# A change to a kernel

A Trainium2 kernel in raw Bass. Each change is traced through the code before it is run; then its result is given, and at the end why.

## The inputs

From the reference program:

~~~python
D_MODEL = 1024
BATCH = 1
SEQ = 256
DEPTH = 2
CHUNK = 64
HEAD_DIM = 64
D_POOL = D_MODEL // 4
POOL_WINDOWS = (2, 4, 8, 16)
N_POOL_GROUPS = len(POOL_WINDOWS)
POOL_GROUP = D_POOL // N_POOL_GROUPS
D_CHUNK = 3 * D_MODEL // 8
N_CHUNK_HEADS = D_CHUNK // HEAD_DIM
LEFT_CHUNKS = 8
BAND = (LEFT_CHUNKS + 1) * CHUNK
REL_CLIP = 128
D_SB = D_MODEL - D_POOL - D_CHUNK
N_SB_HEADS = D_SB // HEAD_DIM
SB_BLOCK = 128
D_IN = D_POOL + 3 * D_CHUNK + 3 * D_SB
D_FF = ((8 * D_MODEL // 3 + 127) // 128) * 128
N_EXPERTS = 8
TOP_K = 2
D_FF_EXPERT = D_FF
N_DENSE = (DEPTH + 1) // 2
N_MOE = DEPTH // 2
ALPHA = (2.0 * DEPTH) ** 0.25
BETA = (8.0 * DEPTH) ** -0.25
LN_EPS = 1e-5
RMS_EPS = 1e-6
NEG_INF = -1e30
GRID_W = 64
BLOCK = 128
NA_HEADS = 8
NA_ROW_K = 8
NA_COL_K = 16
SW_Q_HEADS = 8
SW_KV_HEADS = 2
SW_WINDOW = 128
DIFF_HEADS = 4
N_BRANCH = 3
BRANCH_W = 512
D_FF_2 = 2816
ROPE_THETA = 10000.0
EPS = 1e-6
NEG = -1e30
A_W = NA_HEADS * HEAD_DIM
B_QW = SW_Q_HEADS * HEAD_DIM
def setup_inputs(seed=0):
    out = dict(first_inputs(seed))
    for name, value in second_inputs(seed + 1).items():
        if name != "x":
            out[name + "_2"] = value
    return out
def setup_inputs(seed=0):
    import zlib
    import numpy as np
    out = dict(_drawn_inputs(seed))
    spreads = {}
    factors = {'pool_scale': 3.155, 'sw_sink_2': 8.0, 'diff_lambda_k1_2': 4.998, 'ffn2_post_g_2': 2.706}
    for name, (base, spread) in spreads.items():
        noise = np.random.default_rng([zlib.crc32(name.encode()), seed]).standard_normal(out[name].shape)
        drawn = base * np.exp(spread * noise) if base else spread * noise
        out[name] = __import__('jax').numpy.asarray(drawn.astype(out[name].dtype))
    for name, factor in factors.items():
        out[name] = (out[name] * factor).astype(out[name].dtype)
    return out
~~~

## The kernel

This version passes the check below. Parts that the changes do not touch are left out, as marked.

~~~python
import math
from contextlib import ExitStack
import numpy as np
import concourse.bass as bass
from concourse import mybir
F32 = mybir.dt.float32
F32R = mybir.dt.float32r
I32 = mybir.dt.int32
U32 = mybir.dt.uint32
BF16 = mybir.dt.bfloat16
ALU = mybir.AluOpType
ACT = mybir.ActivationFunctionType
AX_X = mybir.AxisListType.X
P = 128
D = 1024
S = 256
TT = S // P
KD = D // P
HD = 64
N_LAYERS = 2
FF = 2816
FCH = 256
N_FCH = FF // FCH
N_EXPERTS = 8
# ... lines 25 to 32 left out
D_IN = 2560
# ... lines 34 to 38 left out
RMS_EPS = 1e-6
# ... lines 40 to 100 left out
class Chunk:
    def __init__(self, half, rest):
        self.half, self.rest = half, rest
    def at(self, base):
        return self.half * 2 + (self.rest + base)
    def turns(self, first):
        return self.half + (self.rest // 2 + first)
    def next(self, n=1):
        return Chunk(self.half, self.rest + n)
# ... lines 110 to 115 left out
def program(nc, a, out):
    with ExitStack() as ctx:
        def sb(name, shape, dt=F32):
            return ctx.enter_context(nc.sbuf_tensor(name, shape, dt))
        def sem(name):
            return ctx.enter_context(nc.semaphore(name))
# ... lines 122 to 130 left out
        rows = sb("rows", [P, TT, D_IN])
        raw_a = sb("raw_a", [P, 2, 4096])
        hi_a = sb("hi_a", [P, 2, 4096], F32R)
        lo_a = sb("lo_a", [P, 2, 4096], F32R)
        with nc.sbuf_tensor("mixb", [P, TT, 3072], F32) as mixb:
            pass
        with nc.sbuf_tensor("lo_b", [P, 2, 2048], F32R) as lo_b:
            pass
# ... lines 139 to 146 stand in the diff
        vec = sb("vec", [P, 2, D])
        qkT = sb("qkT", [P, 2, 512])
        with nc.sbuf_tensor("raw_c", [P, 2048], F32) as raw_c:
            pass
        sc = sb("sc", [P, 2, TT, S])
        pT = sb("pT", [P, 2, TT, S])
        bias = sb("bias", [P, 2, TT, S])
        mask = sb("mask", [P, TT, S])
        ident = sb("ident", [P, P])
        rope = sb("rope", [P, 2, TT, HD])
        pre_g = sb("pre_g", [P, 3 * N_LAYERS * KD])
        stat = sb("stat", [P, 256])
# ... lines 159 to 166 left out
        ss = stat[:, 0:8]
# ... lines 168 to 172 left out
        pre_rstd = stat[:, 152:154]
# ... lines 174 to 177 left out
        esink = stat[:, 48:56].rearrange("p (s t) -> p s t", t=TT)
        rsum = stat[:, 56:64].rearrange("p (s t) -> p s t", t=TT)
        logit = stat[:, 64:80].rearrange("p (t e) -> p t e", t=TT)
        top = stat[:, 80:82]
        rank = stat[:, 208:224].rearrange("p (t e) -> p t e", t=TT)
        gates = stat[:, 104:120].rearrange("p (t e) -> p t e", t=TT)
        gsum = stat[:, 120:122]
# ... lines 185 to 190 stand in the diff
        slot_of = stat[:, 176:192].rearrange("p (t e) -> p t e", t=TT)
        most = stat[:, 192:193]
# ... lines 193 to 195 left out
        before_op = bias[:, 0, 0, P:2 * P]
        any_op = bias[:, 0, 1, 0:P]
# ... lines 198 to 203 stand in the diff
        def places(which):
            return tp[:, which // 2, 8 * which:8 * which + 8]
        def pick(odd):
            return (hT_hi, hT_lo)[odd][:, 2, :]
        def put(odd):
            return (hT_hi, hT_lo)[odd][:, 3, :]
        acc = ctx.enter_context(nc.psum_tensor("acc", [P, 4, 512], F32))
        pp = ctx.enter_context(nc.psum_tensor("pp", [P, TT, 512], F32))
        tp = ctx.enter_context(nc.psum_tensor("tp", [P, 2, 512], F32))
# ... lines 213 to 236 left out
        s_blo = sem("s_blo")
        s_bused = sem("s_bused")
# ... lines 239 to 244 stand in the diff
        s_gained = sem("s_gained")
        s_thi = sem("s_thi")
        s_tlo = sem("s_tlo")
# ... lines 248 to 254 left out
        s_pre = sem("s_pre")
# ... lines 256 to 333 left out
        block = ctx.enter_context(nc.Block())
# ... lines 335 to 505 left out
        def _(pe):
# ... lines 507 to 536 left out
                    turn_tile(0, src, n["rows"] + 1, n["g"], n["lo"])
# ... lines 538 to 557 left out
            def products(out_ap, ks, ts, wh, wl):
                ks = list(ks)
                if n["fresh"]:
# ... lines 561 to 571 left out
                    ks = ks[4:]
# ... lines 573 to 588 left out
            def wait_pp():
                if n["ppa"]:
                    pe.wait_ge(s_ppa, n["ppa"])
                if n["ppv"]:
                    pe.wait_ge(s_ppv, n["ppv"])
            def turn_ahead(g, lo):
                turn_tile(0, x, n["rows"] + 1, g, lo)
                n["ahead"] = 1
            def project_out(width, chunks):
                pe.wait_ge(s_accfree, n["acc"]) if n["acc"] else None
                for j in range(chunks):
                    slot = take_a()
                    wh = hi_a[:, slot, 0:KD * width].rearrange("p (k n) -> p k n", k=KD)
                    wl = lo_a[:, slot, 0:KD * width].rearrange("p (k n) -> p k n", k=KD)
                    for tt in range(TT):
                        wait_tile(tt)
                        for h in range(width // 512):
                            cs = slice(h * 512, (h + 1) * 512)
                            ks, ts = list(range(KD)), slice(tt * P, (tt + 1) * P)
                            if tt == 1 and j + 1 == chunks:
# ... lines 609 to 611 left out
                                ks = ks[6:]
# ... lines 613 to 629 left out
            def gather(e, count):
                turn_pick(e, count)
                one_hot, bank = pick(e.odd), 2 * e.odd
                for k in range(KD):
                    ks = slice(k * P, (k + 1) * P)
# ... lines 635 to 643 left out
            def scatter(tt, bank, odd, halves=(0, 1)):
                lhs = put(odd)[:, tt * P:(tt + 1) * P]
                for h in halves:
                    cs = slice(512 * h, 512 * (h + 1))
                    for part, src in enumerate((y_hi, y_lo)):
# ... lines 649 to 657 stand in the diff
                    wl = lo_a[:, slot, :].rearrange("p (g k n) -> p g k n", g=2, k=KD)
                    pe.wait_ge(s_ahi, a0 + 1)
                    wait_pp()
                    for h in range(2):
                        pe.wait_ge((s_ghifront, s_ghi)[h], 1)
                        for k in range(4 * h, 4 * h + 4):
                            nc.tensor.matmul(pp[:, 0, :], uT_hi[:, k, 0:P], wh[:, :, k, :], start=(k == 0), stop=False,
                                             skip_group_check=True)
                    for h in range(2):
                        pe.wait_ge((s_glofront, s_glo)[h], 1)
                        for k in range(4 * h, 4 * h + 4):
                            nc.tensor.matmul(pp[:, 0, :], uT_lo[:, k, 0:P], wh[:, :, k, :], start=False, stop=False,
                                             skip_group_check=True)
# ... lines 671 to 674 left out
                    mm.then_inc(s_pp, TT)
                def gate_up(c, e, j):
                    if sparse and isinstance(j, int) and j == 0 and is_first(e):
# ... lines 678 to 680 left out
                    pe.wait_ge(s_alo, c.at(a0 + 1))
                    opening = experts == 1 and isinstance(j, int) and j == 1
                    if c.rest == 0:
# ... lines 684 to 696 stand in the diff
                                      lambda k: wh[:, :, k, :], lambda k: wl[:, :, k, :])
                        mm.then_inc(s_pp, TT // tiles)
                def turn(c):
                    bank = (g0 + c.rest) % 2
                    pe.wait_ge(s_ppv, c.half * 4 + (2 * c.rest + 2 + ppv0))
                    pe.wait_ge(s_tlo, c.at(lo0 - 1))
# ... lines 703 to 709 stand in the diff
                    pe.wait_ge(s_blo, c.at(b0 + 1))
                    pe.wait_ge(s_tlo, c.at(lo0 + 1))
                def part(c, kk, tt, e, j, halves=(0, 1)):
                    slot = (b0 - 1 + c.rest) % 2
                    first = isinstance(j, int) and j == 0 and kk == 0 and (sparse or is_first(e))
                    last = isinstance(j, int) and j == N_FCH - 1 and kk == 1 and (sparse or experts == 1 or is_last(e))
                    bank = 2 * e.odd if sparse else 2 * tt
                    hb = hi_c if slot and not sparse or is_last_rows(e, j) and sparse else hi_b
                    k, ts = (slot, slice(kk * P, (kk + 1) * P)) if sparse else (2 * slot + kk,
                                                                                slice(tt * P, (tt + 1) * P))
                    for h in halves:
                        cs = slice(kk * 1024 + h * 512, kk * 1024 + (h + 1) * 512)
                        mm = split3(acc[:, bank + h, :], hT_hi[:, k, ts], hT_lo[:, k, ts], hb[:, cs],
                                    lo_b[:, slot, cs], first, last)
                    return mm
# ... lines 725 to 730 left out
                def head():
                    gate_up(Chunk(0, 0), Expert(0, 0), 0)
                    if experts > 1:
                        turn(Chunk(0, 0))
                def side_b(c, e, j):
                    if not sparse and isinstance(j, int) and j == 0 and is_first(e):
# ... lines 737 to 746 stand in the diff
                        part(c, 0, 0, e, j)
                        turn(c.next())
# ... lines 749 to 754 stand in the diff
                    if j == 1 and not is_last(e):
                        turn_pick(Expert(None, 1 - e.odd), e.index + 2)
# ... lines 757 to 765 left out
                def tail(c, e, j):
# ... lines 767 to 782 left out
                    for tt in range(TT):
                        if experts == 1 and tt == 1:
                            part(Chunk(c.half, c.rest - 1), 1, 1, e, j - 1).then_inc(s_bused, 1)
                        for h in range(2):
# ... lines 787 to 806 stand in the diff
                maps = MAPS[kind]
                items = maps // 2 if kind == "diff" else maps
                per = maps // items
                vw = 128 if kind == "diff" else HD
                m0, i0, tq0 = n["map"], n["item"], n["qkT"]
# ... lines 812 to 821 left out
                def qk(m):
                    M = m0 + m
# ... lines 824 to 914 left out
            slot = [0]
# ... lines 916 to 921 stand in the diff
                    for _ in range(count):
# ... lines 923 to 929 left out
                        if what == "out":
                            bank, ks, cs = half, range(4), slice(512 * half, 512 * half + 512)
                            pe.wait_ge(s_tlo, turned[tt])
                        else:
                            bank, ks, cs = tt, range(4 * half, 4 * half + 4), slice(0, width)
                            wait_tile(tt)
                        if (what == "out" or half == 0) and fill_free[bank] is not None:
                            pe.wait_ge(*fill_free[bank])
                        depth = 4 if what == "out" else KD
                        wh = hi_a[:, slot[0], 0:depth * width].rearrange("p (k n) -> p k n", k=depth)
                        wl = lo_a[:, slot[0], 0:depth * width].rearrange("p (k n) -> p k n", k=depth)
# ... lines 941 to 960 left out
                def turn(src, c0, tt):
                    n["lo"] += 1
                    group([(kk * P, src[:, tt, c0 + kk * P:c0 + (kk + 1) * P]) for kk in range(4)],
                          (s_tlo, n["lo"]), 0)
                    n["g"] += 1
                    turned[tt] = n["lo"]
# ... lines 967 to 1104 left out
                def turn(tt, k0, bank):
                    n["rows"] += 1
                    n["lo"] += 1
                    n["g"] += 1
                    turned[tt, k0] = n["lo"]
                    pe.wait_ge(s_rows, n["rows"])
                    src = [t[:, tt, (k0 + kk) * P:(k0 + kk + 1) * P] for kk in range(4)]
                    if bank is not None:
                        group([(kk * P, src[kk]) for kk in range(4)], (s_tlo, n["lo"]), bank)
                        return
                    pe.wait_ge(*fill_free[0])
                    for kk in range(4):
                        mm = nc.tensor.transpose(pp[:, 0, kk * P:(kk + 1) * P], src[kk], ident[:, :])
                    mm.then_inc(s_tps, 1)
                    fill_free[0] = (s_tlo, n["lo"])
# ... lines 1120 to 1254 left out
            for i in range(N_LAYERS):
                transpose_rows(x, at=6, idle=0 if i else 8)
                first_mixer(i)
                transpose_rows(x, at=KD if i else 6, idle=16 if i else 4)
# ... lines 1259 to 1261 left out
                else:
                    ffn(1)
            for l in range(N_LAYERS):
# ... lines 1265 to 1275 stand in the diff
            landed = [-16, -16]
            n["b"], n["bu"] = 1, 2
            landed_b = [0, 0]
            def hi_chunk_a(freed=None):
# ... lines 1280 to 1284 left out
                nc.scalar.activation(hi_a[:, slot, :], raw_a[:, slot, :], ACT.Copy).then_inc(s_ahi, 1)
                n["a"] += 1
            def hi_tile(tt, gained=False):
                for g in range(2):
# ... lines 1289 to 1293 left out
                    else:
                        act.wait_ge(s_tps, n["g"])
                        src = tp[:, (n["g"] - 1) % 2, :]
                    nc.scalar.activation(uT_hi[:, 4 * g:4 * g + 4, tt * P:(tt + 1) * P],
                                         src.rearrange("p (k s) -> p k s", k=4), ACT.Copy).then_inc(s_thi, 1)
            def hi_turned(tt):
                n["g"] += 1
                act.wait_ge(s_tps, n["g"])
                nc.scalar.activation(hT_hi[:, :, tt * P:(tt + 1) * P], tp[:, 0, :].rearrange("p (k s) -> p k s", k=4),
                                     ACT.Copy).then_inc(s_thi, 1)
# ... lines 1304 to 1329 left out
            def gathered_opening():
# ... lines 1331 to 1335 left out
                nc.scalar.activation(put(0), pp[:, 1, 0:S], ACT.Copy)
            def split_y(odd):
                nc.scalar.activation(y_hi[:, :].rearrange("p (h c) -> p h c", h=2), acc[:, 2 * odd:2 * odd + 2, :],
                                     ACT.Copy).then_inc(s_yhi, 1)
            def split_y_half(odd, h):
                nc.scalar.activation(y_hi[:, 512 * h:512 * h + 512], acc[:, 2 * odd + h, :], ACT.Copy) \
                  .then_inc(s_yhi, 1)
# ... lines 1343 to 1348 stand in the diff
                    if final and isinstance(c.half, int) and c.at(0) >= last - 1:
                        return
                    slot = (a1 + c.rest) % 2
                    if part == 0:
                        act.wait_ge(s_al[slot], c.turns(0) * 32 + (base[slot] + 32))
# ... lines 1354 to 1371 stand in the diff
                        act.wait_ge(s_bl[slot], c.turns(0) * 16 + (base_b[slot] + 16))
                    else:
                        act.wait_ge(s_blast, 16)
                    nc.scalar.activation(dst[:, :], raw_b[:, slot, :] if src is None else src, ACT.Copy) \
                      .then_inc(s_bhi, 1)
                def last_rows(c):
                    act.wait_ge(s_bused, c.at(bu0 - 1))
                    hi_rows(c, hi_c if (b0 - 1 + c.rest) % 2 else hi_b)
                def down_side(c, src=None):
                    slot = (b0 - 1 + c.rest) % 2
                    hi_hidden(c)
                    act.wait_ge(s_bused, c.at(bu0 if sparse else bu0 - 1))
                    hi_rows(c, hi_c if slot and not sparse else hi_b, src)
                def head():
                    if sparse:
                        nc.scalar.activation(stat[:, 146:147], zcol, ACT.Silu)
                    if scaled:
                        n["pre"] += 1
                        act.wait_ge(s_pre, n["pre"])
                    body(Chunk(0, 0), Expert(0, 0), None)
                def body(c, e, j):
# ... lines 1393 to 1405 left out
                    if experts == 1 and isinstance(j, int) and j == N_FCH - 1:
# ... lines 1407 to 1409 left out
                        hi_hidden(c)
# ... lines 1411 to 1416 stand in the diff
                    if sparse and isinstance(j, int) and j == 0:
                        act.wait_ge(s_bused, c.at(bu0))
                        split_y(1 - e.odd)
                    if sparse and isinstance(j, int) and j == 4 and not is_last(e):
# ... lines 1421 to 1432 left out
                        landed_b[(b0 - 1 + c) % 2] += 16
# ... lines 1434 to 1441 stand in the diff
                    for d in src.shape[1:]:
# ... lines 1443 to 1449 left out
                    if n["ss"]:
                        act.wait_ge(s_ss, n["ss"])
# ... lines 1452 to 1454 left out
            def soft_exp(m, kind):
                M = n["m0"] + m
# ... lines 1457 to 1471 left out
            def sb_sigmoids(m):
                M = n["m0"] + m
# ... lines 1474 to 1477 left out
            def attend(kind, between, behind, item, turned=None):
# ... lines 1479 to 1482 left out
                def pair():
                    n["g"] += 1
                    act.wait_ge(s_tps, n["g"])
                    nc.scalar.activation(qkT[:, n["qkT"] % 2, :], tp[:, 0, :], ACT.Copy).then_inc(s_qkT, 1)
# ... lines 1487 to 1774 left out
        def _(dve):
            n = Tally()
            def link(ins):
                n["dve"] += 1
                ins.then_inc(s_dve, 1)
                dve.wait_ge(s_dve, n["dve"])
# ... lines 1781 to 1797 left out
            def lo_tile(tt, gained=False):
                for g in range(2):
# ... lines 1800 to 1803 left out
                    ks, ts = slice(4 * g, 4 * g + 4), slice(tt * P, (tt + 1) * P)
# ... lines 1805 to 1814 left out
            def lo_halves(size=4096, parts=(0, 1)):
# ... lines 1816 to 1819 left out
                for part in parts:
                    dve.wait_ge(*((s_ahalf, n["half"]), (s_ahi, n["a"]))[part])
                    cs = slice(part * size // 2, (part + 1) * size // 2)
                    ins = nc.vector.tensor_tensor(lo_a[:, slot, cs], raw_a[:, slot, cs],
                                                  hi_a[:, slot, cs].bitcast(F32), ALU.subtract)
                    if part:
                        ins.then_inc(s_alo, 1)
# ... lines 1827 to 1834 left out
            def wait_pre():
                n["pre"] += 1
                dve.wait_ge(s_pre, n["pre"])
            def write_pick(e, count):
                for tt in range(TT):
                    ins = nc.vector.tensor_scalar(pick(e.odd)[:, tt * P:(tt + 1) * P], slot_ids,
                                                  slot_of[:, tt, bass.ds(count, 1)], None, ALU.is_equal)
                ins.then_inc(s_pick, 1)
# ... lines 1843 to 1862 left out
            def split_y(odd, count):
                dve.wait_ge(s_yhi, count)
                nc.vector.tensor_tensor(y_lo[:, :].rearrange("p (h c) -> p h c", h=2), acc[:, 2 * odd:2 * odd + 2, :],
                                        y_hi[:, :].rearrange("p (h c) -> p h c", h=2).bitcast(F32),
                                        ALU.subtract).then_inc(s_ylo, 1)
            def split_y_half(odd, count, h):
                dve.wait_ge(s_yhi, count)
                cs = slice(512 * h, 512 * h + 512)
                nc.vector.tensor_tensor(y_lo[:, cs], acc[:, 2 * odd + h, :], y_hi[:, cs].bitcast(F32), ALU.subtract) \
                  .then_inc(s_ylo, 1)
            def merge(tt, bank, e):
                dve.wait_ge(s_merged, e * 2 + 1)
                o = merged[:, tt, :].rearrange("p (h c) -> p h c", h=2)
                nc.vector.scalar_tensor_tensor(out=o, in0=acc[:, bank:bank + 2, :],
                                               scalar=gates[:, tt, bass.ds(e, 1)], in1=o, op0=ALU.mult,
# ... lines 1878 to 1886 stand in the diff
                def lo_next(c, part):
                    if final and isinstance(c.half, int) and c.at(0) >= N_FCH - 2:
                        return
                    slot = (a1 + c.rest) % 2
                    dve.wait_ge((s_ahalf, s_ahi)[part], c.at((half0, a1)[part] + 1))
                    cs = slice(part * 2048, (part + 1) * 2048)
                    ins = nc.vector.tensor_tensor(lo_a[:, slot, cs], raw_a[:, slot, cs],
# ... lines 1894 to 1907 stand in the diff
                                                                 scalar=gates[:, tt, bass.ds(e.index, 1)],
                                                                 in1=u, op0=ALU.mult, op1=ALU.mult)
                        ins.then_inc(s_ppv, TT // tiles)
# ... lines 1911 to 1919 stand in the diff
                    dve.wait_ge(s_bhi, c.at(b0 + 1))
# ... lines 1921 to 1923 left out
                    if own:
                        dve.wait_ge(s_bused, c.at(bu0 - 1))
                        src = raw_c[:, :]
                    nc.vector.tensor_tensor(lo_b[:, slot, :], src, hb[:, :].bitcast(F32),
                                            ALU.subtract).then_inc(s_blo, 1)
# ... lines 1929 to 1981 left out
                n["a"] += k
# ... lines 1983 to 1989 stand in the diff
                return rest
            def norm_sum(tt, sparse=False, factor=ALPHA):
                bank = 2 - 2 * tt if sparse else 2 * tt
                for h in range(2):
                    dve.wait_ge((s_accfront, s_acc)[h][tt], n["acc"])
                    o, y = x[:, tt, 512 * h:512 * h + 512], acc[:, bank + h, :]
                    total = (sm, smb)[h][:, tt:tt + 1]
                    if sparse:
                        ins = nc.vector.scalar_tensor_tensor(out=o, in0=y, scalar=gates[:, tt, N_EXPERTS - 1:N_EXPERTS],
                                                             in1=o, op0=ALU.mult, op1=ALU.add, accum_out=total)
                    else:
                        ins = nc.vector.scalar_tensor_tensor(out=o, in0=o, scalar=factor, in1=y, op0=ALU.mult,
                                                             op1=ALU.add, accum_out=total)
                link(ins)
                nc.vector.tensor_scalar(nmean[:, tt:tt + 1], sm[:, tt:tt + 1], smb[:, tt:tt + 1], -1.0 / D * D ** -0.5,
                                        ALU.add, ALU.mult).then_inc(s_nmean, 1)
# ... lines 2006 to 2044 left out
            def post_front(tt, slot):
                for h in range(2):
# ... lines 2047 to 2049 left out
                    ins = nc.vector.tensor_tensor(merged[:, tt, cs], acc[:, 2 * tt + h, :], vec[:, slot, cs], ALU.mult)
# ... lines 2051 to 2074 left out
            def attend(kind, dst, ahead, item, done=None, opening=None, early=None):
# ... lines 2076 to 2080 left out
                def scores(m):
                    M = m0 + m
# ... lines 2083 to 2121 left out
                def stick(m):
                    M = m0 + m
# ... lines 2124 to 2134 left out
                def combine(it):
                    M = m0 + 2 * it
# ... lines 2137 to 2151 left out
                def output(it):
                    I, M = i0 + it, m0 + it
# ... lines 2154 to 2405 left out
                def turn(which):
                    dve.wait_ge(s_fea, evicted[which][0])
                    dve.wait_ge(s_fev, evicted[which][1])
                    rotate(projected(which)[1], 2 if which == "kb" else 8, which == "qb")
# ... lines 2410 to 2619 left out
        def _(g):
            n = Tally()
            def link(ins):
                n["pool"] += 1
                ins.then_inc(s_pool, 1)
                g.wait_ge(s_pool, n["pool"])
# ... lines 2626 to 2634 left out
            def root(count, c0, c1, eps, signalled):
                n["ss"] += count
                if count:
                    g.wait_ge(s_ss, n["ss"])
                dst = pre_rstd if signalled is s_pre else rstd[:, c0:c1]
                link(nc.gpsimd.tensor_scalar(ss[:, c0:c1], ss[:, c0:c1], eps, None, ALU.add))
                nc.gpsimd.tensor_tensor(dst, ss[:, c0:c1], half_pow[:, c0:c1], ALU.pow).then_inc(signalled, 1)
# ... lines 2642 to 2674 left out
            def layer_norm():
                for tt in range(TT):
# ... lines 2677 to 2693 stand in the diff
                    g.dma_start(x_rows[tt * P:(tt + 1) * P, :], x[:, tt, :]).then_inc(s_xstored, 16)
                g.wait_ge(s_xstored, 16 * TT)
                for e in range(1, N_EXPERTS):
# ... lines 2697 to 2699 left out
                    g.indirect_dma_start(out=picked[:, :], out_offset=None, in_=x_rows,
                                         in_offset=bass.IndirectOffsetOnAxis(ap=token_at[:, 0:1], axis=0),
                                         bounds_check=S - 1, oob_is_err=False).then_inc(s_picked, 16)
# ... lines 2703 to 2709 left out
            def rotate(c0):
                for tt in range(TT):
                    v = mixb[:, tt, c0:c0 + 512].rearrange("p (h d) -> p h d", d=HD)
                    w = t[:, tt, 0:512].rearrange("p (h d) -> p h d", d=HD)
                    for half in range(2):
                        o = slice(32 * half, 32 * half + 32)
                        i_ = slice(32 - 32 * half, 64 - 32 * half)
                        ins = nc.gpsimd.tensor_tensor(w[:, :, o], v[:, :, i_],
# ... lines 2718 to 2734 left out
            for i in range(N_LAYERS):
# ... lines 2736 to 2754 left out
                    nc.gpsimd.memset(merged[:, :, :], 0.0).then_inc(s_merged, 1)
                layer_norm()
# ... lines 2757 to 2763 stand in the diff
                g.dma_start(sink[:, :], row_bcast(a["sw_sink_2"][l])).then_inc(s_lam, 16)
                load_mask(2)
# ... lines 2766 to 2779 left out
                store_bias(NA_HEADS - 1)
                for slot in range(2):
# ... lines 2782 to 2788 stand in the diff
                     .then_inc(s_biasl[slot], 16)
# ... lines 2790 to 2804 left out
                root(0, 0, 6, RMS_EPS / (1.0 - lam_init) ** 2, s_rstd)
                n["sum"] += 1
                g.wait_ge(s_sum, n["sum"])
                root(0, 6, 8, RMS_EPS / (1.0 - lam_init) ** 2, s_rstd)
# ... lines 2809 to 2818 stand in the diff
def by_chunk(w, widths):
    *lead, rows, _ = w.shape
    v = np.moveaxis(w.reshape(*lead, rows // P, P, -1), -3, -2)
    parts = np.split(v, np.cumsum(widths)[:-1], axis=-1)
    return np.ascontiguousarray(np.concatenate([p.reshape(*lead, P, -1) for p in parts], axis=-1))
def gate_and_up(gate, up):
# ... lines 2825 to 2834 left out
def laid_out(inputs):
    w = {k: np.asarray(v) for k, v in inputs.items()}
    out = {name: np.ascontiguousarray(w[name]) for name in NAMES}
    pre = np.stack([w["ffn1_pre_g_2"], w["mix_pre_g_2"], w["ffn2_pre_g_2"]], axis=1)
# ... lines 2839 to 2871 left out
~~~

## The check

Each version is built for the chip and then run in the instruction-level simulator with its race detector on. The run must end, and the outputs must be finite and agree with the reference within bounds. A version can fail by a data race, a semaphore race, a deadlock, NaN or inf, wrong values, a read of memory that it has not written, or a refusal by the build. The simulator fills memory that was never written with NaN and refuses most reads of bytes that still belong to an earlier tile.

## Change 1, to the kernel above

~~~diff
--- before.py
+++ after.py
@@ -139,8 +139,8 @@
         raw_b = sb("raw_b", [P, 2, 2048])
         hi_b = sb("hi_b", [P, 2048], F32R)
         x = sb("x", [P, TT, D])
-        uT_hi = sb("uT_hi", [P, KD, S], F32R)
-        uT_lo = sb("uT_lo", [P, KD, S], F32R)
+        uT = sb("uT", [P, 2, KD, S], F32R)
+        uT_hi, uT_lo = uT[:, 0, :, :], uT[:, 1, :, :]
         hT_hi = sb("hT_hi", [P, 4, S], F32R)
         hT_lo = sb("hT_lo", [P, 4, S], F32R)
         merged = sb("merged", [P, TT, D])
@@ -185,6 +185,7 @@
         lam_s = stat[:, 124:126]
         lam_e = stat[:, 126:128]
         nlam = stat[:, 128:129]
+        post_eps = stat[:, 224:226]
         nsink = stat[:, 136:144]
         zcol = stat[:, 144:145]
         chosen = stat[:, 160:176].rearrange("p (t e) -> p t e", t=TT)
@@ -198,6 +199,9 @@
         token_ids = bias[:, 1, 0, :]
         token_sum = stat[:, 194:195]
         hi_c = x_hi[:, :, :].rearrange("p t d -> p (t d)")
+        by_token = qkT[:, 0, 0:S]
+        def block_bank(block, g):
+            return (pp[:, 1 - g, :] if block else tp[:, g, :])
         def centred(tt):
             return rows[:, 0, 512 + D * tt:512 + D * (tt + 1)]
         sums = rows[0:64, :, 0:512]
@@ -239,6 +243,10 @@
         s_pp = sem("s_pp")
         s_ppa = sem("s_ppa")
         s_ppv = sem("s_ppv")
+        s_gate = sem("s_gate")
+        s_low = sem("s_low")
+        s_gsum = sem("s_gsum")
+        s_bytoken = sem("s_bytoken")
         s_acc = [sem("s_acc0"), sem("s_acc1")]
         s_accfree = sem("s_accfree")
         s_tps = sem("s_tps")
@@ -649,9 +657,36 @@
                         mm = nc.tensor.matmul(acc[:, bank + h, :], lhs, src[:, cs], start=(part == 0),
                                               stop=(part == 1), skip_group_check=True)
                 return mm
-            def ffn(experts, sparse=False, ahead=False):
+            def ffn(experts, sparse=False, ahead=False, scaled=False):
                 a0, b0, g0, lo0, ppv0 = n["a"], n["b"], n["g"], n["lo"], n["ppv"]
                 tiles = 1 if sparse else TT
+                dense = experts == 1
+                turns = 1 + scaled if dense else experts * N_FCH
+                if scaled:
+                    n["pre"] += 1
+                def turn_factors():
+                    pe.wait_ge(s_pre, n["pre"])
+                    for tt in range(TT):
+                        mm = nc.tensor.transpose(pp[:, 0, tt * P:(tt + 1) * P],
+                                                 pre_rstd[:, tt:tt + 1].to_broadcast([P, P]), ident[:, :])
+                    mm.then_inc(s_tps, 1)
+                def gate_up_blocks(slot, opening):
+                    wh = hi_a[:, slot, :].rearrange("p (g k n) -> p g k n", g=2, k=KD)
+                    wl = lo_a[:, slot, :].rearrange("p (g k n) -> p g k n", g=2, k=KD)
+                    for block in range(2):
+                        if opening and block == 1:
+                            turn(Chunk(0, 0))
+                        ws = slice(block * P, (block + 1) * P)
+                        for g in range(2):
+                            if opening and block and g:
+                                pe.wait_ge(s_tlo, lo0 + 1)
+                            bank = block_bank(block, g)
+                            for k in range(KD):
+                                nc.tensor.matmul(bank.rearrange("p (c s) -> p c s", c=2), wh[:, g, k, ws], uT[:, :, k, :],
+                                                 start=(k == 0), stop=False, skip_group_check=True)
+                                mm = nc.tensor.matmul(bank[:, 0:S], wl[:, g, k, ws], uT_hi[:, k, :], start=False,
+                                                      stop=(k == KD - 1), skip_group_check=True)
+                            mm.then_inc((s_gate, s_pp)[g], 1)
                 def gate_up_gathered():
                     slot = a0 % 2
                     wh = hi_a[:, slot, :].rearrange("p (g k n) -> p g k n", g=2, k=KD)
@@ -684,13 +719,16 @@
                         wait_pp()
                     else:
                         pe.wait_ge(s_ppv, c.half * 4 + (2 * c.rest - opening + ppv0))
+                    if dense and not (isinstance(j, int) and j == 0):
+                        if opening and scaled:
+                            turn_factors()
+                        gate_up_blocks(slot, opening)
+                        return
                     if sparse and isinstance(j, int) and j == 0:
                         pe.wait_ge(s_glo, e.index + 1)
                     wh = hi_a[:, slot, :].rearrange("p (g k n) -> p g k n", g=2, k=KD)
                     wl = lo_a[:, slot, :].rearrange("p (g k n) -> p g k n", g=2, k=KD)
                     for tt in range(tiles):
-                        if opening and tt == 1:
-                            turn(Chunk(c.half, c.rest - 1))
                         wait_tile(tt)
                         tile = e.odd if sparse else tt
                         mm = products(pp[:, tt, :], range(KD), slice(tile * P, (tile + 1) * P),
@@ -703,7 +741,7 @@
                     for kk in range(2):
                         for tt in range(tiles):
                             at = (kk * tiles + tt) * P
-                            mm = nc.tensor.transpose(tp[:, bank, at:at + P],
+                            mm = nc.tensor.transpose((pp[:, 0, :] if dense else tp[:, bank, :])[:, at:at + P],
                                                      rows[:, tt, FCH + kk * P:FCH + (kk + 1) * P], ident[:, :])
                     mm.then_inc(s_tps, 1)
                 def enter(c):
@@ -737,10 +775,8 @@
                         pe.wait_ge(s_accfree, n["acc"])
                     if experts == 1 and isinstance(j, int) and j == N_FCH - 2:
                         enter(c)
-                        part(c, 0, 0, e, j)
-                        turn(c.next())
-                        part(c, 0, 1, e, j)
-                        part(c, 1, 0, e, j)
+                        for kk, tt in ((0, 0), (0, 1), (1, 0)):
+                            part(c, kk, tt, e, j)
                         return
                     if sparse and is_last(e) and isinstance(j, int) and j == N_FCH - 2:
                         enter(c)
@@ -749,6 +785,8 @@
                         part(c, 1, 0, e, j).then_inc(s_bused, 1)
                         return
                     down(c, e, j).then_inc(s_bused, 1)
+                    if dense:
+                        return
                     turn(c.next())
                     if not sparse or not isinstance(j, int):
                         return
@@ -787,20 +825,20 @@
                             part(c, 0, tt, e, j, (h,))
                             if ahead and tt == 1 and h == 1:
                                 bank_free[0] = bank_free[1] = (s_tlo, lo0 + experts * N_FCH)
-                                turn_ahead(g0 + experts * N_FCH, lo0 + experts * N_FCH)
+                                turn_ahead(g0 + turns, lo0 + experts * N_FCH)
                             part(c, 1, tt, e, j, (h,)).then_inc((s_accfront, s_acc)[h][tt], 1)
                 ffn_walk(pe, experts, gate_up, side_b, head, tail)
                 k = experts * N_FCH
                 n["a"] += k
                 n["b"] += k
-                n["g"] += k
+                n["g"] += turns
                 n["lo"] += k
                 n["pp"] += 2 * k
                 n["ppa"] += 2 * k
                 n["ppv"] += 2 * k
                 if not ahead:
                     bank_free[0] = bank_free[1] = (s_tlo, n["lo"])
-                pp_free[:] = [(s_ppv, n["ppv"] - 1), (s_ppv, n["ppv"])]
+                pp_free[:] = [(s_ppv, n["ppv"] - (not dense)), (s_ppv, n["ppv"])]
                 n["acc"] += 1
             def attend(kind, src, between, behind, item):
                 q0, k0, v0 = MIX_AT[kind]
@@ -916,6 +954,7 @@
             fill_free = [None, None]
             def mixer():
                 n["unit"] = 0
+                n["pre"] += 1
                 fill_free[:] = pp_free
                 turned, evicted = {}, {}
                 def units(count):
@@ -1265,11 +1304,11 @@
                 if l == 0:
                     spin(40, pp[:, 1, 0:P])
                 transpose_rows(x, at=7 if l else 6, idle=0 if l else 8)
-                ffn(1, ahead=True)
+                ffn(1, ahead=True, scaled=True)
                 transpose_rows(x, at=7)
                 mixer()
                 transpose_rows(x, at=7)
-                ffn(1, ahead=l + 1 < N_LAYERS)
+                ffn(1, ahead=l + 1 < N_LAYERS, scaled=True)
         @block.scalar
         def _(act):
             n = Tally()
@@ -1343,6 +1382,8 @@
             def ffn(experts, final=False, sparse=False, scaled=False):
                 a1, b0, g0, pp0, bu0 = n["a"], n["b"], n["g"], n["pp"], n["bu"]
                 tiles = 1 if sparse else TT
+                dense, gate0 = experts == 1, n["gate"]
+                turns = 1 + scaled if dense else experts * N_FCH
                 last = experts * N_FCH - 1
                 base, base_b = list(landed), list(landed_b)
                 def hi_next(c, part):
@@ -1354,18 +1395,42 @@
                     cs = slice(part * 2048, (part + 1) * 2048)
                     nc.scalar.activation(hi_a[:, slot, cs], raw_a[:, slot, cs], ACT.Copy) \
                       .then_inc((s_ahalf, s_ahi)[part], 1)
+                def is_opening(c):
+                    return isinstance(c.half, int) and c.at(0) == 0
+                def low_part(c, block, g):
+                    if g:
+                        act.wait_ge(s_pp, c.half * 4 + (2 * c.rest + block + 1 + pp0))
+                    else:
+                        act.wait_ge(s_gate, c.half * 4 + (2 * c.rest + block - 1 + gate0))
+                    nc.scalar.activation(rows[:, block, (2 + g) * FCH:(3 + g) * FCH], block_bank(block, g)[:, S:2 * S],
+                                         ACT.Copy).then_inc(s_low, 1)
                 def silu(c, which=range(tiles)):
                     for tt in which:
+                        if dense and not is_opening(c):
+                            low_part(c, tt, 0)
+                            act.wait_ge(s_gsum, c.half * 4 + (2 * c.rest + tt - 1 + gate0))
+                            nc.scalar.activation(rows[:, tt, 0:FCH], rows[:, tt, 0:FCH], ACT.Silu).then_inc(s_ppa, 1)
+                            low_part(c, tt, 1)
+                            continue
                         act.wait_ge(s_pp, c.half * 4 + (2 * c.rest + tt + 1 + TT - tiles + pp0))
                         nc.scalar.activation(rows[:, tt, 0:FCH], pp[:, tt, 0:FCH], ACT.Silu,
                                              scale=pre_rstd[:, tt:tt + 1] if scaled else 1.0) \
                           .then_inc(s_ppa, TT // tiles)
                 def hi_hidden(c):
                     slot = (b0 - 1 + c.rest) % 2
-                    act.wait_ge(s_tps, c.at(g0 + 1))
+                    if dense and not is_opening(c):
+                        act.wait_ge(s_ppv, c.half * 4 + (2 * c.rest + 2 + pp0))
+                        nc.scalar.activation(hT_hi[:, 2 * slot:2 * slot + 2, :], rows[:, :, FCH:2 * FCH], ACT.Copy) \
+                          .then_inc(s_thi, 1)
+                        return
+                    act.wait_ge(s_tps, c.at(g0 + turns if dense else g0 + 1))
                     ks = slice(slot, slot + 1) if sparse else slice(2 * slot, 2 * slot + 2)
                     nc.scalar.activation(hT_hi[:, ks, :].rearrange("p k s -> p (k s)"),
-                                         tp[:, (g0 + c.rest) % 2, 0:tiles * S], ACT.Copy).then_inc(s_thi, 1)
+                                         (pp[:, 0, :] if dense else tp[:, (g0 + c.rest) % 2, :])[:, 0:tiles * S],
+                                         ACT.Copy).then_inc(s_thi, 1)
+                def factors():
+                    act.wait_ge(s_tps, g0 + 1)
+                    nc.scalar.activation(by_token, pp[:, 0, 0:S], ACT.Copy).then_inc(s_bytoken, 1)
                 def hi_rows(c, dst, src=None):
                     slot = (b0 - 1 + c.rest) % 2
                     if src is None:
@@ -1411,6 +1476,8 @@
                         hi_next(c, 0)
                     else:
                         silu(c)
+                        if scaled and is_opening(c):
+                            factors()
                         hi_next(c, 0)
                         down_side(c, raw_c[:, :] if is_last_rows(e, j) else None)
                     hi_next(c, 1)
@@ -1434,8 +1501,10 @@
                 n["bu"] += k - 1
                 n["a"] += k
                 n["b"] += k
-                n["g"] += k
+                n["g"] += turns
                 n["pp"] += 2 * k
+                if dense:
+                    n["gate"] += 2 * (k - 1)
             def squares(srcs, unused=None):
                 for src, col, b, scale in srcs:
                     w = 1
@@ -1878,9 +1947,16 @@
                                                op1=ALU.add).then_inc(s_merged, 1)
             def ffn(experts, final=False, sparse=False, scaled=False):
                 a1, b0, g0, hi0, ppa0, half0 = n["a"], n["b"], n["g"], n["thi"], n["ppa"], n["half"]
+                low0 = n["low"]
                 bu0 = n["bu"] + 2
                 tiles = 1 if sparse else TT
+                dense = experts == 1
+                turns = 1 + scaled if dense else experts * N_FCH
                 left = []
+                if scaled:
+                    n["bytoken"] += 1
+                def is_opening(c):
+                    return isinstance(c.half, int) and c.at(0) == 0
                 def rest():
                     for c, part in left:
                         lo_next(c, part)
@@ -1894,14 +1970,27 @@
                                                   hi_a[:, slot, cs].bitcast(F32), ALU.subtract)
                     if part:
                         ins.then_inc(s_alo, 1)
+                def block_sums(c, block):
+                    gate, low_gate, low_up = (rows[:, block, k * FCH:(k + 1) * FCH] for k in (0, 2, 3))
+                    dve.wait_ge(s_low, c.half * 8 + (4 * c.rest + 2 * block - 3 + low0))
+                    ins = nc.vector.tensor_tensor(gate, block_bank(block, 0)[:, 0:S], low_gate, ALU.add)
+                    if scaled:
+                        if isinstance(c.half, int) and c.at(0) == 1 and block == 0:
+                            dve.wait_ge(s_bytoken, n["bytoken"])
+                        ins = nc.vector.tensor_tensor(gate, gate, by_token, ALU.mult)
+                    ins.then_inc(s_gsum, 1)
+                    dve.wait_ge(s_low, c.half * 8 + (4 * c.rest + 2 * block - 2 + low0))
+                    nc.vector.tensor_tensor(low_up, block_bank(block, 1)[:, 0:S], low_up, ALU.add)
+                    dve.wait_ge(s_ppa, c.half * 4 + (2 * c.rest + block + 1 + ppa0))
+                    nc.vector.tensor_tensor(rows[:, block, FCH:2 * FCH], gate, low_up, ALU.mult).then_inc(s_ppv, 1)
                 def hidden(c, e, which=range(tiles)):
                     for tt in which:
+                        if dense and not is_opening(c):
+                            block_sums(c, tt)
+                            continue
                         dve.wait_ge(s_ppa, c.half * 4 + (2 * c.rest + tt + 1 + TT - tiles + ppa0))
                         o, s, u = rows[:, tt, FCH:2 * FCH], rows[:, tt, 0:FCH], pp[:, tt, FCH:2 * FCH]
-                        if scaled:
-                            ins = nc.vector.scalar_tensor_tensor(out=o, in0=s, scalar=pre_rstd[:, tt:tt + 1], in1=u,
-                                                                 op0=ALU.mult, op1=ALU.mult)
-                        elif experts == 1 or sparse:
+                        if experts == 1 or sparse:
                             ins = nc.vector.tensor_tensor(o, s, u, ALU.mult)
                         else:
                             ins = nc.vector.scalar_tensor_tensor(out=o, in0=s,
@@ -1911,9 +2000,14 @@
                 def turned(c):
                     slot = (b0 + c.rest) % 2
                     dve.wait_ge(s_thi, c.at(hi0 + 1))
+                    if dense and not is_opening(c):
+                        ks = slice(2 * slot, 2 * slot + 2)
+                        nc.vector.tensor_tensor(hT_lo[:, ks, :], rows[:, :, FCH:2 * FCH], hT_hi[:, ks, :].bitcast(F32),
+                                                ALU.subtract).then_inc(s_tlo, 1)
+                        return
                     ks = slice(slot, slot + 1) if sparse else slice(2 * slot, 2 * slot + 2)
                     nc.vector.tensor_tensor(hT_lo[:, ks, :].rearrange("p k s -> p (k s)"),
-                                            tp[:, (g0 + c.rest) % 2, 0:tiles * S],
+                                            (pp[:, 0, :] if dense else tp[:, (g0 + c.rest) % 2, :])[:, 0:tiles * S],
                                             hT_hi[:, ks, :].rearrange("p k s -> p (k s)").bitcast(F32),
                                             ALU.subtract).then_inc(s_tlo, 1)
                 def lo_b_rows(c, spare=False, own=False):
@@ -1983,7 +2077,9 @@
                 n["half"] += k
                 n["b"] += k
                 n["bu"] += k - 1
-                n["g"] += k
+                n["g"] += turns
+                if dense:
+                    n["low"] += 4 * (k - 1)
                 n["thi"] += k
                 n["pp"] += 2 * k
                 n["ppa"] += 2 * k
@@ -2677,17 +2773,20 @@
                     root(1, 6 + tt, 7 + tt, LN_EPS, s_rstd)
                 load_gain()
                 load_gain()
-            def post_norm(factor):
+            def post_norm(factor, unscaled=False):
                 for tt in range(TT):
                     n["ss"] += 2
                     g.wait_ge(s_ss, n["ss"])
                     link(nc.gpsimd.tensor_scalar(ss[:, tt:tt + 1], ss[:, tt:tt + 1], ssb[:, tt:tt + 1],
-                                                 RMS_EPS / factor ** 2, ALU.add, ALU.add))
+                                                 post_eps[:, tt:tt + 1] if unscaled else RMS_EPS / factor ** 2,
+                                                 ALU.add, ALU.add))
                     nc.gpsimd.tensor_tensor(rstd[:, tt:tt + 1], ss[:, tt:tt + 1], half_pow[:, tt:tt + 1], ALU.pow) \
                       .then_inc(s_rstd, 1)
                 load_gain()
-            def pre_norm():
+            def pre_norm(factor=None):
                 root(2, 2, 4, RMS_EPS, s_pre)
+                if factor:
+                    link(nc.gpsimd.tensor_scalar(post_eps, ss[:, 2:4], RMS_EPS / factor ** 2, None, ALU.mult))
             def rows_of_experts():
                 for tt in range(TT):
                     g.wait_ge(s_xhi, tt + 1)
@@ -2757,7 +2856,7 @@
                 if i == 1:
                     rows_of_experts()
                 layer_norm()
-            pre_norm()
+            pre_norm(0.5)
             for l in range(N_LAYERS):
                 for k, name in enumerate(("q1", "k1", "q2", "k2")):
                     g.dma_start(lam4[:, k, :], row_bcast(a["diff_lambda_%s_2" % name][l])).then_inc(s_lam, 16)
@@ -2782,7 +2881,7 @@
                     n["nb_st%d" % slot] += 16
                     g.wait_ge(s_nbst[slot], n["nb_st%d" % slot])
                 load_mask(3)
-                post_norm(0.5)
+                post_norm(0.5, True)
                 pre_norm()
                 def load_na(h, slot):
                     g.dma_start(bias[:, slot, :, :], na_bias[h].rearrange("(t p) k -> p t k", p=P)) \
@@ -2809,10 +2908,10 @@
                 load_gain()
                 load_gain()
                 post_norm(0.5)
-                pre_norm()
-                post_norm(0.5)
+                pre_norm(0.5)
+                post_norm(0.5, True)
                 if l + 1 < N_LAYERS:
-                    pre_norm()
+                    pre_norm(0.5)
 NAMES = ["x", "pool_w", "pool_scale", "g_mix", "ln1_g", "ln1_b", "ln2_g", "ln2_b", "moe_router",
          "ffn1_post_g_2", "sw_sink_2", "diff_lambda_q1_2", "diff_lambda_k1_2",
          "diff_lambda_q2_2", "diff_lambda_k2_2", "diff_subln_g_2", "b_gate_2", "mix_post_g_2", "ffn2_post_g_2"]
~~~

### Trace

1. The hunks, in order.
- Allocations: `uT_hi`/`uT_lo` become views of one `uT [P, 2, KD, S]`, the same bytes in total. `post_eps` = stat 224:226. `by_token` = `qkT[:, 0, 0:S]`. `block_bank` maps block 0 to tp 0/1 and block 1 to pp 1/0.
- Semaphores: `s_gate`, `s_low`, `s_gsum`, `s_bytoken`.
- PE ffn: `turn_factors` transposes broadcast rstd into pp bank 0. `gate_up_blocks` runs dense chunks 1..10 with weights stationary. `turn` uses pp bank 0 when dense and is called once. `n["g"]` grows by `turns`, which when dense is 2 if scaled and 1 otherwise.
- PE mixer: `n["pre"] += 1`. The calls pass `scaled=True`.
- ACT: `low_part`, a new `silu`, `hi_hidden`, and `factors`.
- DVE: `block_sums`, `hidden`, and `turned`. The scaled multiply by `pre_rstd` goes.
- Pool: `post_norm(..., True)` takes `post_eps`; `pre_norm(factor)` writes it.

2. Is the algebra sound? Up is no longer multiplied by rstd, so y becomes y/rstd and its mean square grows by 1/rstd². The matching epsilon is eps·(ms+eps). `root` leaves ms+eps in `ss[:, 2:4]`, and `post_eps` is that times `RMS_EPS / factor ** 2`. Chunk 0 takes `tensor_tensor(o, s, u, ALU.mult)` with silu scaled, so it is unscaled in the same way. The values agree.

3. Is `post_eps` ordered? It is written inside `link`, and so is the add in `root` that it reads. Pool waits on both. The later `post_norm` read is linked before the next `pre_norm(0.5)` overwrites it. Both pointer scalars of that add are fp32. Whether stat 224:226 has another owner among the unprinted names cannot be seen.

4. PSUM arithmetic of one block. `bank` has 512 fp32 columns, one bank. The moving operand `uT[:, :, k, :]` is 2×256 columns. k=0 starts the whole bank, and the low weights then add to columns 0:S only. Gate = bank[0:S] + bank[S:2S], which `low_part` and `block_sums` form. `hT` needs [ff, token], which the blocks give directly, so no transpose is needed. Correct.

5. Counts at chunk 1 (half 0, rest 1). ACT `low_part(c,0,0)` waits for s_gate at gate0+1, the first increment by PE. For g=1 it waits s_pp at pp0+3: chunk 0 gave 2 and block 0 gives the third. DVE waits s_low at +1 and +2 for block 0, +3 and +4 for block 1. s_gsum is waited at +1 and +2. ACT performs low 1, waits gsum 1, silu, low 2; DVE performs sum, gsum, then waits low 2 and s_ppa+3. No cycle. At chunk 10, s_gate reaches 20 and s_low 40, matching `n["gate"] += 2 * (k - 1)` and `n["low"] += 4 * (k - 1)`. s_pre also lines up: 1 for ffn, 2 for the mixer, 3 for the second ffn.

6. Bank reuse at chunk 1. PE waits `s_ppv` at 2·1−1+ppv0 = ppv0+1, so DVE has finished tile 0 of chunk 0 and pp bank 0 is free. `turn_factors` writes pp[:, 0, 0:256] and raises s_tps to g0+1. Block 0 then fills tp 0 and tp 1; later chunks wait for s_ppv of both previous blocks. Those transitions are covered.

7. Who protects the factors in pp bank 0? After `turn_factors`, `gate_up_blocks(slot, True)` issues 32 block-0 matmuls into tp with no wait. Then at block 1 it calls `turn(Chunk(0, 0))`. Its waits are:
- `pe.wait_ge(s_ppv, ... 2 * c.rest + 2 + ppv0)`, which is ppv0+2;
- `pe.wait_ge(s_tlo, c.at(lo0 - 1))`, which is lo0−1 and older still.

It then transposes into `(pp[:, 0, :] if dense ...)[:, at:at + P]` for at = 0, 128, 256, 384, covering the factor columns 0:256. The reader is ACT `factors`: `act.wait_ge(s_tps, g0 + 1)` followed by a copy of `pp[:, 0, 0:S]` with `.then_inc(s_bytoken, 1)`.

8. Does either wait imply that read? s_ppv = ppv0+2 comes from DVE `hidden` of tile 1 of chunk 0, which needs s_ppa from `silu(c)` tile 1. ACT issues `factors()` after that silu. So ppv0+2 can be reached before `factors` has read. The wait for s_alo stands before `turn_factors` in `gate_up`, so it cannot cover a read which begins only after `turn_factors`. `s_bytoken` is waited only by DVE in `block_sums`, at chunk 1 block 0. No PE line waits for it. `pe.wait_ge(s_tlo, lo0 + 1)` comes later, after the overwrite. This is an unordered ACT read against PE writes of the same PSUM bytes, and in time a possible collision in one bank × quadrant, which the Trainium skill's PSUM page says raises PSUM_COLLISION rather than stalling. It occurs in each scaled ffn.

9. DVE neighbours in `block_sums`. With scaled, `gate` is written by the add and then read by `tensor_tensor(gate, gate, by_token, ALU.mult)`. Only chunk 1 block 0 has a wait between them, on `s_bytoken`, which says nothing about DVE completion. The add carries no increment when scaled, since `ins` is rebound. The Trainium skill's VectorE page says the DRAIN does not make a same-engine read after write safe. `low_up` is likewise written without an increment, then read by the final multiply after a wait on `s_ppa`, whose ACT increment follows s_gsum and not the `low_up` add. Elsewhere the kernel uses `link` for this. So there is a second unordered dependency, present even in the unscaled ffn of the first half.

10. Other places. `qkT[:, 0, :]` as `by_token` is written before the mixer uses it and after the earlier attention. ACT `silu` on rows waits for s_gsum. `hi_hidden` waits for both blocks through s_ppv, and `turned` waits s_thi before reading rows. In block 1, g=1 overwrites bank 0 only after s_tlo lo0+1. The last `turn_ahead` uses `g0 + turns`, matching the fewer s_tps increments. Nothing further contradicts.

11. Weighing. The arithmetic and the counts hold, and no deadlock appears. Missing orders remain: the DVE self-dependencies in `block_sums`, met first in the unscaled dense ffn if they are tracked, and the PE overwrite of pp bank 0 against ACT `factors`, which no printed line orders. Both fall in the same class, so the forecast is a data race report.

Verdict before the run: it fails with a data race (chance of passing: 6 in 100).

### Result

The version failed with a data race.

~~~text
RaceCondition: Single-core race (core 0)
READ(rows) without proper synchronization with prior op WRITE(rows) which is DVE instruction #134, but this READ is only synchronized with DVE instructions through #133.
Prior Instruction I-17257 : DVE TensorTensor wait:S[s_low]>=2 out=[dt.float32@rows_set+768:[[5120, 128], [1, 256]]] in=[dt.float32@tp_set+512:[[1024, 128], [1, 256]], dt.float32@rows_set+768:[[5120, 128], [1, 256]]] op=AluOpType.add 
Current Instruction I-17259 : DVE TensorTensor wait:S[s_ppa]>=3 out=[dt.float32@rows_set+256:[[5120, 128], [1, 256]]] in=[dt.float32@rows_set:[[5120, 128], [1, 256]], dt.float32@rows_set+768:[[5120, 128], [1, 256]]] op=AluOpType.mult  update:S[s_ppv]++1
~~~

## Trying a fix

Step 9 found this: I-17259, the final multiply of `block_sums`, reads `low_up` (rows+768) from I-17257, DVE #134, while `s_ppa` >= 3 orders it only through #133. The adds need counted completion waits, valid in the looped chunks too. Step 9's scaled `gate` product and step 8's PE overwrite before `factors` are mended alike.

~~~diff
--- before.py
+++ after.py
@@ -247,4 +247,5 @@
         s_low = sem("s_low")
         s_gsum = sem("s_gsum")
+        s_added = sem("s_added")
         s_bytoken = sem("s_bytoken")
         s_acc = [sem("s_acc0"), sem("s_acc1")]
@@ -665,4 +666,5 @@
                 if scaled:
                     n["pre"] += 1
+                    n["bytoken"] += 1
                 def turn_factors():
                     pe.wait_ge(s_pre, n["pre"])
@@ -676,4 +678,6 @@
                     for block in range(2):
                         if opening and block == 1:
+                            if scaled:
+                                pe.wait_ge(s_bytoken, n["bytoken"])
                             turn(Chunk(0, 0))
                         ws = slice(block * P, (block + 1) * P)
@@ -1949,4 +1953,5 @@
                 a1, b0, g0, hi0, ppa0, half0 = n["a"], n["b"], n["g"], n["thi"], n["ppa"], n["half"]
                 low0 = n["low"]
+                added0, adds = n["added"], 2 if scaled else 1
                 bu0 = n["bu"] + 2
                 tiles = 1 if sparse else TT
@@ -1976,4 +1981,6 @@
                     ins = nc.vector.tensor_tensor(gate, block_bank(block, 0)[:, 0:S], low_gate, ALU.add)
                     if scaled:
+                        ins.then_inc(s_added, 1)
+                        dve.wait_ge(s_added, c.half * (4 * adds) + (adds * (2 * c.rest + block - 2) + 1 + added0))
                         if isinstance(c.half, int) and c.at(0) == 1 and block == 0:
                             dve.wait_ge(s_bytoken, n["bytoken"])
@@ -1981,6 +1988,7 @@
                     ins.then_inc(s_gsum, 1)
                     dve.wait_ge(s_low, c.half * 8 + (4 * c.rest + 2 * block - 2 + low0))
-                    nc.vector.tensor_tensor(low_up, block_bank(block, 1)[:, 0:S], low_up, ALU.add)
+                    nc.vector.tensor_tensor(low_up, block_bank(block, 1)[:, 0:S], low_up, ALU.add).then_inc(s_added, 1)
                     dve.wait_ge(s_ppa, c.half * 4 + (2 * c.rest + block + 1 + ppa0))
+                    dve.wait_ge(s_added, c.half * (4 * adds) + (adds * (2 * c.rest + block - 1) + added0))
                     nc.vector.tensor_tensor(rows[:, block, FCH:2 * FCH], gate, low_up, ALU.mult).then_inc(s_ppv, 1)
                 def hidden(c, e, which=range(tiles)):
@@ -2081,4 +2089,5 @@
                 if dense:
                     n["low"] += 4 * (k - 1)
+                    n["added"] += 2 * adds * (k - 1)
                 n["thi"] += k
                 n["pp"] += 2 * k
~~~

`s_added` rises once per block unscaled and twice scaled, so at chunk 1 block 0 the waits are 1, or 1 and 2, and each chunk adds 2 or 4. PE's wait on `s_bytoken` closes no cycle, since `factors` needs only `turn_factors` and ACT's earlier work. Risks are one more semaphore, the left-out order of `turned` and `hidden`, and an unprinted owner of stat 224:226. A pass is likelier than not. Chance of passing: 77 in 100.

The patched version passed the check.

The run confirms that the counts of `s_added` hold and that PE's wait on `s_bytoken` ends without a deadlock; the patched version was not run on a chip. The patch cures the reported pair and keeps the change. The scaled `gate` wait and PE's wait went in with the reported pair's cure, so no run tests either alone.

## Why change 1 failed

The rule is the checker's: a read after a write needs a wait that implies the write's completion or an explicit drain, on one engine too. The Trainium skill's VectorE page supports it, since the DRAIN does not make such a read safe. Before the change `hidden` made one Vector operation of each tile, from ACT's silu and a PSUM bank, so no Vector result fed another there.

ACT raises `s_ppa` before the second `low_part` raises `s_low`, so the `s_ppa` wait is already met when the `low_up` add starts. It leaves no gap, and no DVE compute op stands between. A chip could therefore read stale `low_up` columns (not run).

The trace in hindsight. The forecast of a data race was right. Step 9 decided it, with the right reason why `s_ppa` does not help, and step 11 placed it first in the unscaled ffn.

The result settles that the checker tracks same-engine DVE pairs. It does not show the scaled `gate` pair of step 9 or the pp bank 0 overwrite of steps 7 and 8. Both were unordered in the failing code, neither was reported by a run, and the patched version orders both. Step 3 left another owner of stat 224:226 open over unprinted names; the pass reports no conflict there. Step 10's claim that `by_token` comes after the earlier attention rests on left-out lines.

To carry over. When a change chains Vector instructions through one buffer, check for each write-then-read pair that a wait between them implies the write's completion, or that an explicit drain stands between them. The wait may be fed by that write, by a later Vector compute instruction, or by an engine that had waited for one of these; a wait on another engine's semaphore covers the Vector instructions only up to the one which that engine had waited for.
